# A change to a kernel

A Trainium2 kernel in Tile. Each change is traced through the code before it is run; then its result is given, and at the end why.

## The inputs

From the reference program:

~~~python
D_MODEL = 2048
BATCH = 1
SEQ = 256
DEPTH = 1
MOBA_HEADS = 8
MOBA_HEAD_DIM = 128
MOBA_WIDTH = MOBA_HEADS * MOBA_HEAD_DIM
MOBA_BLOCK = 256
MOBA_TOPK = 3
MOBA_Q_CHUNK = 64
PARTIAL_ROPE_DIM = MOBA_HEAD_DIM // 4
MLA_HEADS = 8
MLA_NOPE_DIM = 128
MLA_ROPE_DIM = 64
MLA_V_DIM = 128
MLA_Q_RANK = 512
MLA_KV_RANK = 256
MLA_WIDTH = MLA_HEADS * MLA_V_DIM
MLA_Q_BLOCK = 128
ROPE_THETA = 500000.0
D_FF = -(-8 * D_MODEL // (3 * 256)) * 256
EPS = 1e-6
N_BRANCHES = 2
IN_SIZES = (MOBA_WIDTH, MOBA_WIDTH, MOBA_WIDTH, MLA_Q_RANK, MLA_KV_RANK, MLA_ROPE_DIM, N_BRANCHES * D_MODEL)
IN_COLS = sum(IN_SIZES)
GLA_HEADS = 4
GLA_DK = 128
GLA_DV = 256
GLA_RANK = 16
GLA_TAU = 16.0
GLA_CHUNK = 64
DIFF_HEADS = 4
DIFF_DQK = 128
DIFF_DV = 2 * DIFF_DQK
Q_BLOCK = 128
D_FF_2 = 5632
CONV_W = 3
GLA_QK = GLA_HEADS * GLA_DK
GLA_V = GLA_HEADS * GLA_DV
DIFF_QK = DIFF_HEADS * 2 * DIFF_DQK
DIFF_V = DIFF_HEADS * DIFF_DV
MIX_WIDTH = GLA_V + DIFF_V
IN_COLS_2 = sum(IN_SPLITS)
def setup_inputs(seed=0):
    out = dict(first_inputs(seed))
    for name, value in second_inputs(seed + 1).items():
        if name != "x":
            out[name + "_2"] = value
    return out
def setup_inputs(seed=0):
    import zlib
    import numpy as np
    out = dict(_drawn_inputs(seed))
    spreads = {}
    factors = {'attn_norm': 5.311,
     'q_norm': 8.0,
     'kv_norm': 8.0,
     'b_alpha_2': 2.754,
     'lambda_q1_2': 8.0,
     'conv_b_2': 4.983,
     'ffn_norm': 8.0}
    for name, (base, spread) in spreads.items():
        noise = np.random.default_rng([zlib.crc32(name.encode()), seed]).standard_normal(out[name].shape)
        drawn = base * np.exp(spread * noise) if base else spread * noise
        out[name] = __import__('jax').numpy.asarray(drawn.astype(out[name].dtype))
    for name, factor in factors.items():
        out[name] = (out[name] * factor).astype(out[name].dtype)
    return out
~~~

## The kernel

This version passes the check below. Parts that the changes do not touch are left out, as marked.

~~~python
import math
from contextlib import ExitStack
import numpy as np
import concourse.bass as bass
import concourse.tile as tile
from concourse import mybir
F32 = mybir.dt.float32
F32R = mybir.dt.float32r
I32 = mybir.dt.int32
MASKT = mybir.dt.int8
AF = mybir.ActivationFunctionType
ALU = mybir.AluOpType
AX = mybir.AxisListType
P = 128
S = 256
D = 2048
KD = D // P
FF = 5632
KF = FF // P
EPS = 1e-6
NEG = -1.0e30
ROPE_THETA = 500000.0
# ... lines 23 to 33 stand in the diff
    return [kts[i:i + 8] for i in range(0, len(kts), 8)]
VA_COLS = ((0, 298), (298, 660), (660, 1024))
DV_COLS = ((0, 330), (330, 676), (676, 1024))
OPS = ("B11", "B22", "t1", "t3", "t2", "B21", "t4")
ROLES = {"B11": 0, "B22": 1, "t1": 2, "t3": 3, "t2": 4, "B21": 5, "t4": 6, "std": 7}
EARLY, LATE = (0, 2, 3, 4), (1, 5, 6, 7)
def group_order(npairs, rest, lead=0):
    rest, out = list(rest)[lead:], list(rest)[:lead]
    for c in range(0, npairs, 2):
# ... lines 43 to 49 stand in the diff
def weight_plan():
    plan, orders = [], {}
    def unit(key, *segs):
        plan.append((key, segs))
    def group(key, w, kts, ranges):
        for c, ch in enumerate(_chunks(kts)):
            unit(key + (c,), (w, ch, ranges))
    def agroup(key, w, ranges):
        for c in range(4):
            unit(key + (c,), (w, list(range(4 * c, 4 * c + 4)), ranges))
    def tgroup(key, w, kts, pairs, col, col2=None, lead=0):
        kts = list(kts)
        w1, w2 = (w, w) if isinstance(w, str) else w
        c1 = [(col, col + 512)]
        col2 = col2 or (col + 512 if isinstance(w, str) else col)
        c2 = [(col2, col2 + 512)]
        rest = [k for k in range(len(kts)) if not any(k in p for p in pairs)]
        for c in range(0, len(pairs), 2):
            pp = pairs[c:c + 2]
            ka, kb = [kts[a] for a, _ in pp], [kts[b] for _, b in pp]
            seg = lambda w, kk, c: [(w, [k], c) for k in kk]
            unit(key + ("pair", c, 0), *seg(w1, ka, c1), *seg(w2, kb, c2))
            unit(key + ("pair", c, 1), *seg(w2, ka, c2), *seg(w1, kb, c1))
        for i in range(0, len(rest), 2):
            unit(key + ("std", i), *[x for k in rest[i:i + 2] for x in ((w1, [kts[k]], c1), (w2, [kts[k]], c2))])
        orders[key] = group_order(len(pairs), rest, lead)
    for c in range(8):
        unit(("lat", c), ("w_in", [2 * c, 2 * c + 1], [(3072, 3840)]))
    def uq(u):
        segs = []
        for g in (2 * u, 2 * u + 1):
# ... lines 81 to 84 left out
            segs.append(("w_uq", [0, 1, 2, 3], rr))
# ... lines 86 to 92 left out
    uq(0)
    gate(0)
    uq(1)
    gate(1)
    unit(("kn",), *[("w_ukv", [0, 1], [(256 * h, 256 * h + 128) for h in (2 * g, 2 * g + 1)]) for g in range(4)])
    unit(("vb",), *[("w_ukv", [0, 1], [(256 * h + 128, 256 * h + 256) for h in range(4 * g, 4 * g + 4)])
                    for g in range(2)])
    for j in range(2, 16):
        if j < 10:
            h = j - 2
            perm = ((0, 16), (32, 48), (16, 32), (48, 128))
            group(("qk", h), "w_in", range(16), [(o + 128 * h + a, o + 128 * h + b) for o in (0, 1024) for a, b in perm])
        gate(j)
    for j in range(16):
        cr = [(128 * j, 128 * j + 128)]
        unit(("br", j), ("w_branch_a", list(range(8)), cr), ("w_branch_b", list(range(8)), cr))
    for g in range(2):
        tgroup(("out", g), "w_out", range(16), OUT_PAIRS, 1024 * g)
    for p, (i0, n) in enumerate(PARTS):
# ... lines 112 to 118 stand in the diff
        group(("gqk", h), "w_in_2", range(16), [(128 * h, 128 * h + 128), (512 + 128 * h, 640 + 128 * h)])
    for h in range(4):
        group(("dq", h), "w_in_2", range(16), [(3088 + 256 * h, 3344 + 256 * h)])
        group(("dk", h), "w_in_2", range(16), [(4112 + 256 * h, 4368 + 256 * h)])
    for g in range(2):
        agroup(("gv", g), "w_in_2", [(1024 + 512 * g, 1536 + 512 * g)])
    for g in range(4):
        group(("gg", g), "w_in_2", range(16), [(2048 + 256 * g, 2304 + 256 * g)])
    for g in range(2):
        tgroup(("wo", g), "w_o_2", list(range(8, 16)) + list(range(8)), WO_PAIRS, 1024 * g)
    for p, (i0, n) in enumerate(PARTS):
# ... lines 130 to 136 stand in the diff
PLAN, ORDERS = weight_plan()
UNIT_OF = {key: i for i, (key, _) in enumerate(PLAN)}
UNIT_COLS = [sum(len(kts) * _width(rr) for _, kts, rr in segs) for _, segs in PLAN]
def stream():
    out, u, seen = [], 0, set()
    while u < len(PLAN):
        key, n = PLAN[u][0], UNIT_COLS[u]
        of = key[:-2] if "std" in key else key[:-3] if "pair" in key else None
        if of in ORDERS:
            if of not in seen:
                seen.add(of)
                i = 0
                for x in ORDERS[of]:
                    if isinstance(x, int):
                        v = UNIT_OF[of + ("std", i // 2 * 2)]
                        out.append((v, 1024 * (i % 2), 1024 * (i % 2) + 1024))
                        i += 1
                    else:
                        v = UNIT_OF[of + ("pair", x[0], 0)]
                        out.append((x[1], v, UNIT_COLS[v] // 2))
        elif key[0] != "lat":
# ... lines 158 to 213 left out
class Acts:
    def __init__(self, items, n):
        self.items, self.n = items, n
    def __len__(self):
        return self.n
    def __getitem__(self, k):
        return self.items[k]
class Prog:
    PUMP_NS = 2400
    ACTIVE = 2
    def __init__(self, tc, t, dbg=None, stop=None):
        self.tc, self.nc, self.t = tc, tc.nc, t
        self.dbg, self.stop = dbg or {}, stop
        self.urgent, self.active, self.queue = [], [], []
# ... lines 228 to 231 left out
        self.live, self.trb = 0, None
        self.map = list(range(8))
        self.one = None
    def add(self, gen, urgent=False):
        t = Task(gen)
        (self.urgent if urgent else self.queue).append(t)
        return t
    def pump(self):
        while len(self.active) < self.ACTIVE and self.queue:
            self.active.append(self.queue.pop(0))
        for t in self.urgent + self.active:
            t.step()
        self.urgent = [t for t in self.urgent if not t.done]
        self.active = [t for t in self.active if not t.done]
    def finish(self, *tasks):
        while not all(t.done for t in tasks):
            self.pump()
    def finish_all(self):
        while self.urgent or self.active or self.queue:
# ... lines 251 to 273 left out
        return self.psp.tile([P, 512], F32, tag=f"bank{i}", name=tag, bufs=1)
    def tmp(self, tag="tmp", bufs=6):
        return self.ringa.tile([P, S], F32, tag=tag, name=tag, bufs=bufs)
    def load(self, *key):
        u = UNIT_OF[key]
        parts, n = [], 0
        while n < UNIT_COLS[u]:
# ... lines 281 to 283 left out
            parts.append((p[1], p[2], wh, wl))
# ... lines 285 to 311 left out
        return self.wp.tile([P, 1024], F32, tag="raw", name="raw", bufs=6)
    def fetch(self):
# ... lines 314 to 316 left out
        if self.live == 6 and p[0] not in ("t3", "t2", "t4"):
# ... lines 318 to 326 left out
        else:
            op, u, n = p
            parts = self.parts.setdefault(u, {})
            if op == "t1":
                parts["B12"] = get(u + 1, 0, n)
            elif op in ("B11", "B22"):
                parts[op] = get(u, 0 if op == "B11" else n, n if op == "B11" else 2 * n)
            elif op == "B21":
                parts[op] = get(u + 1, n, 2 * n)
            raw = None
        self.raws.append((p, raw))
        return True
    def divide(self):
        p, raw = self.raws.pop(0)
        if isinstance(p[0], int):
            n = p[2] - p[1]
        else:
            op, u, n = p
            parts = self.parts[u]
            to, a, b = {"B11": ("B11", 0, 0), "B22": ("B22", 0, 0), "B21": ("B21", 0, 0), "t1": ("B11", "B11", "B12"),
                        "t3": ("B12", "B12", "B22"), "t2": ("B11", "B11", "B22"), "t4": ("B11", "B11", "B21")}[op]
            raw = parts[to]
            if op == "t2":
# ... lines 350 to 352 left out
        wh, wl = self.high(raw, n)
        self.low_due()
        self.due = (wl, raw, wh, n, p[0])
        self.split.append((p, wh, wl))
    def low_due(self):
        if self.due:
            self.low(*self.due[:4])
            if self.due[4] not in ("B11", "t1", "t2", "B22"):
# ... lines 361 to 364 left out
        wp, bufs = (self.wx, self.wxn) if self.wx and self.nhalf % (4 + self.wxn) >= 4 else (self.wp, 4)
        wh = wp.tile([P, 1024], F32R, tag="wh", name="wh", bufs=bufs)
# ... lines 367 to 372 left out
        wh, wl = self.high(raw, n)
        self.low(wl, raw, wh, n)
        return wh, wl
    def load_unit(self, u, cuts=None, between=None):
# ... lines 377 to 379 left out
        for i, (a, b) in enumerate(zip([0] + cuts, cuts)):
            raw = self.raw(b - a)
            self.nc.sync.dma_start(raw[:, :b - a], self.t["w"][u][:, a:b])
            raws.append((a, b, raw))
# ... lines 384 to 386 left out
    def hl(self, src, scale=None):
        nc = self.nc
        o = self.hlp.tile([P, 2, S], F32R, tag="hl", name="hl", bufs=32)
        if scale is None:
            nc.scalar.activation(o[:, 0, :], src, AF.Copy)
            nc.vector.tensor_tensor(o[:, 1, :], src, o[:, 0, :].bitcast(F32), op=ALU.subtract)
        else:
            nc.scalar.activation(o[:, 0, :], src, AF.Copy, scale=scale)
            nc.vector.scalar_tensor_tensor(o[:, 1, :], src, scale, o[:, 0, :].bitcast(F32),
# ... lines 396 to 399 left out
        wh, wl = w
# ... lines 401 to 420 left out
        nc = self.nc
        accs = [self.bank("acc") for _ in range(2)]
        n = len(xs)
        for c in range(n // per):
            get = get_unit(c)
            for kk in range(per):
                k = c * per + kk
                wh, wl = get(kk * width, width)
                for t in range(2):
                    ts = slice(t * P, t * P + P)
                    xh, xl = xs[k][:, 0, ts], xs[k][:, 1, ts]
                    acc = accs[t][:, :width]
                    nc.tensor.matmul(acc, xh, wh, start=(k == 0), stop=False)
                    nc.tensor.matmul(acc, xh, wl, start=False, stop=False)
                    nc.tensor.matmul(acc, xl, wh, start=False, stop=(k == n - 1))
                    self.tick(655 * width // 512)
        return accs
    def joined(self, a, acc):
        if a is None:
# ... lines 440 to 446 stand in the diff
        b1, b2 = xb[:, 0:P], xb[:, P:]
        nc.vector.tensor_tensor(f[:, 0, :], a2, b2, op=ALU.subtract)
# ... lines 449 to 455 stand in the diff
    def group_t(self, key, xs, cs, pairs, early, late, tasks=()):
        nc = self.nc
        b = {}
        place = lambda r: self.psp.tile([P, 512], F32, tag=f"bank{self.map[ROLES[r]]}", name="q", bufs=1)
        self.one = self.map[ROLES["t2"]]
        left = dict.fromkeys(OPS, 3 * len(pairs))
        std = (("B21", "B22"), ("t4", "std"))
        left["std"] = 0
        for r in std[0] + std[1]:
            left[r] += 3 * (len(xs) - 2 * len(pairs))
        total = dict(left)
        def product(r, x, w):
            if r not in b:
                b[r] = place(r)
            for i, j in ((0, 0), (0, 1), (1, 0)):
                nc.tensor.matmul(b[r], x[i], w[j], start=left[r] == total[r], stop=left[r] == 1)
                left[r] -= 1
                self.tick(229)
        t0, t1 = slice(0, P), slice(P, S)
        cut = lambda x, ts: (x[:, 0, ts], x[:, 1, ts])
        for step in ORDERS[key]:
            p, wh, wl = self.take()
            self.fill()
            if isinstance(step, int):
                assert PLAN[p[0]][0][:len(key)] == key, (key, p)
                for t, ts in enumerate((t0, t1)):
                    for m in (1, 0):
                        product(std[t][m], cut(xs[step], ts), [h[:, 512 * m:512 * m + 512] for h in (wh, wl)])
                continue
            c, op = step
            assert p[0] == op and PLAN[p[1]][0] == key + ("pair", c, 0), (key, p)
            if op == "t2":
                self.finish(*tasks)
            for i, (ka, kb) in enumerate(pairs[c:c + 2]):
                w = [h[:, 512 * i:512 * i + 512] for h in (wh, wl)]
                cmb = lambda m: (cs[c + i][:, 0, m, :], cs[c + i][:, 1, m, :])
                x = {"B11": lambda: cut(xs[ka], t0), "B21": lambda: cut(xs[kb], t0), "B22": lambda: cmb(2),
                     "t4": lambda: cut(xs[kb], t1), "t1": lambda: cmb(0), "t2": lambda: cmb(1),
                     "t3": lambda: cmb(3)}[op]()
                product(op, x, w)
            if op == "t4" and not left["t2"]:
                early(b)
                self.one = self.map[ROLES["t3"]]
        late(b)
        self.map = [self.map[i] for i in EARLY + LATE]
        self.one = self.map[ROLES["t2"]]
    def sums(self, b, to=None):
        nc = self.nc
        e, w, v, c = to or [self.fz.tile([P, 512], F32, tag="ft", name="ft", bufs=4) for _ in range(4)]
        nc.scalar.activation(e, b["B11"], AF.Copy)
        nc.vector.tensor_tensor(v, b["t2"], e, op=ALU.subtract)
        nc.vector.tensor_tensor(w, b["t1"], v, op=ALU.add)
        nc.vector.scalar_tensor_tensor(c, b["t3"], -1.0, w, op0=ALU.mult, op1=ALU.add)
        nc.vector.tensor_tensor(v, b["t3"], v, op=ALU.subtract)
        return [e, w, v, c]
    LATE_OF = ("B21", "B22", "t4", "std")
    LATE_IN = (1, 0, 3, 2)
    def blocks(self, h, g):
        return [h[t][:, 1024 * g + 512 * m:1024 * g + 512 * m + 512] for t in range(2) for m in range(2)]
    def residual(self, h, g, new=False):
        nc = self.nc
        at = self.blocks(h, g)
        def early(b):
            if new:
                self.sums(b, at)
                return
            for a, x in zip(at, self.sums(b)):
                nc.vector.tensor_tensor(a, a, x, op=ALU.add)
        def late(b):
            for i in self.LATE_IN:
                nc.vector.tensor_tensor(at[i], b[self.LATE_OF[i]], at[i], op=ALU.add)
        return early, late
    def squares(self, src, ss):
        sq = self.fz.tile([P, 512], F32, tag="sq", name="sq", bufs=1)
        self.nc.scalar.activation(sq, src, AF.Square, accum_out=ss)
    def mean_of(self, ss):
        m = self.small()
# ... lines 533 to 539 stand in the diff
        for _ in range(wait):
            yield
        for i in range(0, n, 2):
            b = self.bank("tr")
            for j in range(2):
                for t in range(2):
                    o = 256 * j + 128 * t
                    self.nc.tensor.transpose(b[:, o:o + P], src[t][:, (i + j) * P:(i + j + 1) * P], self.cst("ident"))
            for j in range(2):
                done(i + j, b[:, 256 * j:256 * j + 256])
            yield
    def sum_halves(self, acc, out=None):
        nc = self.nc
        e = self.tmp("ev", 3)
        nc.scalar.activation(e, acc[:, S:], AF.Copy)
        if out is None:
            out = self.tmp()
        nc.vector.tensor_tensor(out, acc[:, :S], e, op=ALU.add)
        return out
    def evac(self, acc, out, rB, scale=None):
        t = self.sum_halves(acc)
        if scale is None:
            self.nc.vector.tensor_tensor(out, t, rB, op=ALU.mult)
        else:
            self.nc.vector.scalar_tensor_tensor(out, t, scale, rB, op0=ALU.mult, op1=ALU.mult)
# ... lines 565 to 569 left out
    def square(self, src, scale=1.0):
        sq = self.tmp("sq", 2)
        self.nc.scalar.activation(sq, src, AF.Square, scale=scale)
        return sq
    def stat_add(self, acc, src, scale=1.0):
        if acc is None:
            acc = self.tmp("ssq", 2)
            self.nc.scalar.activation(acc, src, AF.Square, scale=scale)
            return acc
        sq = self.square(src, scale)
# ... lines 580 to 610 left out
    def norm(self, res, acc, n, wait=0):
        for _ in range(wait):
            yield
        res.r = self.rsqrt(self.mean_eps(self.stat_sum([acc])[:, 0:2], n))
        yield
        yield
        res.B = self.bcast(res.r)
    def scores(self, pairs, scale, slope=1.0):
# ... lines 619 to 626 left out
        nc.vector.scalar_tensor_tensor(s, b[:, :384], scale, self.amask, op0=ALU.mult, op1=ALU.add)
        nm, l, rl = self.small(), self.small(), self.small()
        tiles = ((0, 128), (128, 384))
# ... lines 630 to 633 left out
        for t, (a, e) in enumerate(tiles):
            nc.scalar.activation(s[:, a:e], s[:, a:e], AF.Exp, scale=slope, bias=nm[:, t:t + 1],
# ... lines 636 to 650 left out
    def softmax_head(self, pairs, scale, v, out):
        nc = self.nc
        p, rl = self.scores(pairs(), scale)
# ... lines 654 to 662 left out
        out.append(self.hl(b[:, :S]))
# ... lines 664 to 666 left out
    def rope_tables(self):
# ... lines 668 to 672 left out
        sn, cs = self.p1.tile([P, 2, S], F32, name="sn"), self.p1.tile([P, 2, S], F32, name="cs")
# ... lines 674 to 696 left out
        nc.scalar.activation(cs, kk, AF.Sin)
        for i in range(2):
            nc.vector.tensor_scalar(sn[:, i, :], sn[:, i, :], self.cst("sgn", i, i + 1), None, op0=ALU.mult)
        self.sn, self.cs = sn, cs
    def rope_mla(self, x, out):
# ... lines 702 to 707 left out
        nc.vector.tensor_tensor(out, x, self.cs[:, 0, :], op=ALU.mult)
        nc.vector.tensor_tensor(out, out, sw, op=ALU.add)
    def rope_moba(self, qk):
# ... lines 711 to 716 left out
        nc.vector.tensor_tensor(qk[0:64], qk[0:64], bc(self.cs), op=ALU.mult)
        nc.vector.tensor_tensor(qk[0:64], qk[0:64], sw, op=ALU.add)
    def block1_mix(self):
# ... lines 720 to 722 left out
        def load_x(c):
            raw = self.hlp.tile([P, 2, S], F32R, tag="hl", name="x", bufs=32).bitcast(F32)
            nc.sync.dma_start(raw, self.t["xT"][:, 2 * c * S:2 * (c + 1) * S].rearrange("p (k t) -> p k t", k=2))
            for k in range(2):
                xs.append(raw[:, k, :])
# ... lines 728 to 731 left out
        for c in range(8):
# ... lines 733 to 740 left out
            for k in kts:
                xh.append(self.hl(xs[k], self.col("attn_norm", k)))
            for k in (kts if c < 6 else range(12, KD) if c == 6 else ()):
                ss = self.stat_add(ss, xs[k])
            if c == 6:
                tx = self.add(self.norm(nx, ss, D), urgent=True)
# ... lines 747 to 752 left out
        def latents(accs, gain):
            hs, st = [], None
            for i, acc in enumerate(accs):
                c = self.evac(acc, self.tmp(), nx.B)
                hs.append(self.hl(c, self.col(gain, i)))
# ... lines 758 to 761 left out
        tq = self.add(self.norm(nq, st, 512, 5), urgent=True)
        ckv, st = latents(accs[4:], "kv_norm")
        tkv = self.add(self.norm(nkv, st, 256, 6), urgent=True)
        vb, va = [[], []], [[t1k("v") for _ in range(4)] for _ in range(2)]
        kr = t1k("kr")
        def va_group(g):
# ... lines 768 to 771 left out
            if g == 0:
                kt = t1k("krt").rearrange("p (t c) -> p t c", t=2)
                for t in range(2):
                    nc.scalar.activation(kt[:, t, :].rearrange("p (i c) -> p i c", i=2),
                                         accs[t][:, 0:64].unsqueeze(1).broadcast_to([P, 2, 64]),
                                         AF.Copy, scale=nx.r[:, t:t + 1])
                self.add(rope_key(kt), urgent=True)
            while a < b:
                e = min(b, (a // S + 1) * S)
                for t in range(2):
                    nc.scalar.activation(va[t][a // S][:, a % S:a % S + e - a], accs[t][:, o:o + e - a], AF.Copy,
                                         scale=nx.r[:, t:t + 1])
# ... lines 784 to 795 left out
        def v_out(dst, accs, r):
            for i in range(2):
                for t in range(2):
                    v = t1k("v")
                    nc.scalar.activation(v, accs[t][:, i * S:(i + 1) * S], AF.Copy, scale=r[:, t:t + 1])
                    dst[t].append(v)
        qn, qr, kn = [], [], []
        def uq(u):
            get = self.load("uq", u)
            for gg in range(2):
# ... lines 806 to 809 left out
                for m in range(2):
                    if u < 2:
                        qn.append(self.evac(accs[m], t1k("qn"), nq.B))
                    else:
                        q0, q1 = t1k("qr0"), t1k("qr")
                        self.evac(accs[m], q0, nq.B)
                        ropes.append(self.add(self.rope_mla(q0, q1)))
                        qr.append(q1)
        def ukv():
            get = self.load("kn")
            for g in range(4):
# ... lines 821 to 824 left out
                for m in range(2):
                    kn.append(self.evac(accs[m], t1k("kn"), nkv.B))
# ... lines 827 to 835 left out
        def gate_group(j):
            accs = self.group_w(("gate", j), xh)
            gates.append([self.evac(accs[m], t1k("gate"), nx.B) for m in range(2)])
        yb, ya, gates = [], [], []
# ... lines 840 to 867 left out
        for j in range(2, 16):
            if j < 10:
                qk_group(j - 2)
            gate_group(j)
        self.finish_all()
        mixed, cm = [], []
        for j in range(16):
            get = self.load("br", j)
            za, zb = gates[j]
            for z in (za, zb):
                nc.scalar.activation(z, z, AF.Sigmoid)
            accs = [self.bank("acc") for _ in range(2)]
            for m, ys in enumerate((ya, yb)):
                for k in range(8):
                    self.mm_w(accs[m], get(1024 * m + 128 * k, 128), ys[k], k == 0, k == 7)
            for m, z in enumerate((za, zb)):
                t = self.sum_halves(accs[m])
                nc.vector.tensor_tensor(z, t, z, op=ALU.mult)
            nc.vector.tensor_tensor(za, za, zb, op=ALU.add)
# ... lines 887 to 893 stand in the diff
        h = [self.hp.tile([P, D], F32, name=f"h{t}") for t in range(2)]
        for t in range(2):
            nc.scalar.dma_start(h[t], self.t["xtok"][:, t * D:(t + 1) * D])
        hn, cs, xg = [], [], {}
        ss = self.ring.tile([P, 2, 4], F32, name="ss", tag="ss", bufs=4)
        def done(j, src):
            hn.append(self.hl(src, self.col("ffn_norm", j)))
            for i, p in enumerate(GU_PAIRS):
                if j in p:
                    x = self.tmp("xg", 3)
                    nc.scalar.activation(x, src, AF.Copy, scale=self.col("ffn_norm", j))
                    xg[j] = x
                    if all(k in xg for k in p):
                        cs.append(self.combos(xg[p[0]], xg[p[1]], self.fz))
        task = None
        for g in range(2):
            early, late = self.residual(h, g)
            self.group_t(("out", g), mixed, cm, OUT_PAIRS, early, late, [task] if task else ())
            for i, a in enumerate(self.blocks(h, g)):
                self.squares(a, ss[:, i // 2, 2 * g + i % 2:2 * g + i % 2 + 1])
            src = [h[t][:, 1024 * g:1024 * g + 1024] for t in range(2)]
            task = self.add(self.turned(src, 8, (lambda g: lambda i, x: done(8 * g + i, x))(g), 2), urgent=True)
        nh = Norm()
        nh.r = self.rsqrt(self.mean_of(ss))
        return h, Acts(hn, KD), cs, nh, task
    def block1_ffn(self, h, hn, cs, nh, th):
        nc = self.nc
# ... lines 921 to 955 stand in the diff
            for g in range(2):
                if last and g:
# ... lines 958 to 964 stand in the diff
                    for i, a in enumerate(self.blocks(h, g)):
                        at = slice(2 * g + i % 2, 2 * g + i % 2 + 1)
                        self.squares(a, sa[:, i // 2, at])
                        nc.vector.tensor_tensor(a, a, gain[:, 512 * (i % 2):512 * (i % 2) + 512], op=ALU.mult)
                        self.squares(a, sb[:, i // 2, at])
                    def done(i, s, g=g):
                        x2.append(self.hl(s, self.col("attn_pre_norm_2", 8 * g + i)))
                    t0 = self.add(self.turned(src, 8, done, 2), urgent=True)
        self.look, self.ahead = 2, False
        self.fill()
        self.one, self.trb = None, (self.nbank + 7) % 8
        n1, n12 = Norm(), Norm()
        n1.r = self.rsqrt(self.mean_of(sa))
        r1sq, ms, m2 = self.small(), self.small(), self.small()
        nc.vector.tensor_tensor(r1sq, n1.r, n1.r, op=ALU.mult)
        nc.vector.reduce_sum(m2, sb, axis=AX.X)
        nc.vector.scalar_tensor_tensor(ms, m2, 1.0 / D, r1sq, op0=ALU.mult, op1=ALU.mult)
        nc.vector.tensor_scalar(ms, ms, EPS, None, op0=ALU.add)
        n12.r = self.small()
        nc.vector.tensor_tensor(n12.r, n1.r, self.rsqrt(ms), op=ALU.mult)
        def factors():
            while not t0.done:
                yield
            n12.B = self.bcast(n12.r)
        return Acts(x2, KD), n1, n12, t0, self.add(factors(), urgent=True)
# ... lines 990 to 1003 left out
    def block2_mix(self, x, nr, tx, tr):
# ... lines 1005 to 1028 left out
        def decay(ga, bT):
# ... lines 1030 to 1042 left out
            for tt in range(2):
                z = self.bank("ms")
                zs.append(z)
# ... lines 1046 to 1049 left out
            nc.scalar.activation(e, e, AF.Exp, scale=-1.0)
# ... lines 1051 to 1060 left out
        def v_group(key, dst, g):
            accs = self.group_a(lambda c: self.load(key, g, c), x, 4)
            self.finish(tr)
            for t in range(2):
                nc.scalar.activation(dst[t][:, 512 * g:512 * g + 512], accs[t], AF.Copy, scale=nr.r[:, t:t + 1])
# ... lines 1066 to 1068 left out
        for g, (a, b) in enumerate(DV_COLS):
# ... lines 1070 to 1073 left out
            for t in range(2):
                if g == 0:
                    nc.scalar.activation(ga[:, t, :], accs[t][:, 0:16], AF.Copy, scale=nr.r[:, t:t + 1])
                nc.scalar.activation(dv[t][:, a:b], accs[t][:, o:n], AF.Copy, scale=nr.r[:, t:t + 1])
# ... lines 1078 to 1098 left out
        def gla_level(n):
# ... lines 1100 to 1131 left out
            nc.scalar.activation(lo, lo, AF.Exp, scale=-1.0)
# ... lines 1133 to 1139 left out
        yd, yg, cw = [], [], []
        def diff(h, q, k):
            yield
            slope = 2.0 ** (-8.0 * (h + 1) / 4)
            p1, rl1 = self.scores(((q[:, 0, :], k[:, 0, :]),), 128.0 ** -0.5 / slope, slope)
            yield
            p2, rl2 = self.scores(((q[:, 1, :], k[:, 1, :]),), 128.0 ** -0.5 / slope, slope)
            ml = self.small()
            nc.vector.tensor_scalar(ml, rl2, lam, None, op0=ALU.mult)
            for t, (a, e) in enumerate(((0, 128), (128, 384))):
                nc.vector.tensor_scalar(p2[:, a:e], p2[:, a:e], ml[:, t:t + 1], None, op0=ALU.mult)
                nc.vector.scalar_tensor_tensor(p1[:, a:e], p1[:, a:e], rl1[:, t:t + 1], p2[:, a:e],
                                               op0=ALU.mult, op1=ALU.subtract)
            yield
            yield
            yield
            pT = self.transp(p1)
            yield
            b = self.bank("ms")
            for d in range(2):
                o = 256 * h + 128 * d
                self.pv(b[:, d * S:(d + 1) * S], dv[0][:, o:o + P], dv[1][:, o:o + P], pT[:, :S], pT[:, S:])
# ... lines 1162 to 1168 stand in the diff
            accs = self.group_w((("dq", "dk")[i % 2], i // 2), x)
            t = pair("dqk")
            for m in range(2):
                self.evac(accs[m], t[:, m, :], nr.B)
            self.add(gla_level(i))
            if i % 2:
                self.add(diff(i // 2, q, t))
            q = t
        gv = [m4("gv") for _ in range(2)]
        v_group("gv", gv, 0)
        v_group("gv", gv, 1)
        gg = self.colt[:, COL_OFF["gla_norm_2"]:COL_OFF["gla_norm_2"] + 2]
        def gla_out(g, go):
            b = self.bank("ms")
            for d in range(2):
                o = 256 * g + 128 * d
                self.pv(b[:, d * S:(d + 1) * S], gv[0][:, o:o + P], gv[1][:, o:o + P], AC[:, g, :], A1[:, g, :])
            yield from self.head_norm(b, gg, go)
        gos = [pair("go") for _ in range(4)]
        tasks = [self.add(gla_out(g, gos[g])) for g in range(4)]
        for g in range(4):
            accs = self.group_w(("gg", g), x)
            zs = []
            for m in range(2):
                z = self.tmp("aux", 5)
                self.evac(accs[m], z, nr.B)
                nc.scalar.activation(z, z, AF.Silu)
                zs.append(z)
            self.finish(tasks[g])
            for m in range(2):
                nc.vector.tensor_tensor(zs[m], gos[g][:, m, :], zs[m], op=ALU.mult)
                yg.append(self.hl(zs[m]))
        self.finish_all()
        return yd + yg, cw
    def block2_out(self, ys, cw, h, n1):
# ... lines 1204 to 1206 left out
        for t in range(2):
            nc.scalar.activation(h[t], h[t], AF.Copy, scale=n1.r[:, t:t + 1])
        self.look, self.ahead = 3, True
        for g in range(2):
            gain = self.row(1, g)
            early, late = self.residual(m, g, new=True)
            self.group_t(("wo", g), ys, cw, WO_PAIRS, early, late)
            at = self.blocks(m, g)
            for i in self.LATE_IN:
                self.squares(at[i], ss[:, i // 2, 2 * g + i % 2:2 * g + i % 2 + 1])
            if g:
                r = self.rsqrt(self.mean_of(ss))
                self.keep_warm(14)
            for i in range(4):
                nc.vector.tensor_tensor(at[i], at[i], gain[:, 512 * (i % 2):512 * (i % 2) + 512], op=ALU.mult)
        xn, cs, xg = [], [], {}
        def done(j, src):
            xn.append(self.hl(src, self.col("ffn_pre_norm_2", j)))
            for p in FI_PAIRS:
                if j in p:
# ... lines 1227 to 1233 stand in the diff
                for t in range(2):
                    nc.vector.scalar_tensor_tensor(h[t][:, at], m[t][:, at], r[:, t:t + 1], h[t][:, at],
                                                   op0=ALU.mult, op1=ALU.add)
                for t in range(2):
                    self.squares(h[t][:, at], sx[:, t, c:c + 1])
                yield from self.turned([h[t][:, at] for t in range(2)], 4, lambda i, x: done(4 * c + i, x), 0)
            nx.r = self.rsqrt(self.mean_of(sx))
        nx = Norm()
        task = self.add(operand(), urgent=True)
        while len(xn) < 2:
            task.step()
        return Acts(xn, KD), cs, nx, task
    def block2_ffn(self, h, xn, cs, nx, tx):
        nc = self.nc
        f = self.m
        self.look = 4
        ss = self.ring.tile([P, 2, 4], F32, name="ss", tag="ss", bufs=4)
        def gated(g, res, acts, ca):
            for i in (0, 2, 1, 3):
                nc.scalar.activation(res[i], res[i], AF.Copy, scale=nx.r[:, i // 2:i // 2 + 1])
            yield
            yield
            ys = {}
            for i in range(4):
                b = self.bank("tr")
                for m in range(2):
                    for t in range(2):
                        o = 256 * m + 128 * t
                        nc.tensor.transpose(b[:, o:o + P], res[2 * t + m][:, P * i:P * i + P], self.cst("ident"))
                au = self.tail.tile([P, 512], F32, tag="au", name="au", bufs=2)
                nc.scalar.activation(au, b, AF.Copy)
                a, u = au[:, :S], au[:, S:]
                j = 4 * g + i
                y = self.tail.tile([P, S], F32, tag="y", name="y", bufs=4)
                nc.scalar.activation(y, a, AF.Identity, scale=self.col("conv_w_2", 88 + j), bias=self.col("conv_b_2", j))
                nc.vector.scalar_tensor_tensor(y[:, 1:], a[:, :S - 1], self.col("conv_w_2", 44 + j), y[:, 1:],
                                               op0=ALU.mult, op1=ALU.add)
                nc.vector.scalar_tensor_tensor(y[:, 2:], a[:, :S - 2], self.col("conv_w_2", j), y[:, 2:],
                                               op0=ALU.mult, op1=ALU.add)
                nc.scalar.activation(y, y, AF.Gelu_apprx_tanh)
                nc.vector.tensor_tensor(y, u, y, op=ALU.mult)
# ... lines 1275 to 1283 stand in the diff
            acts, ca = [], []
            for g in range(i0 // 4, (i0 + n) // 4):
                res = []
                def late(b):
                    for i in (0, 2, 1, 3):
                        nc.vector.tensor_tensor(res[i], b[self.LATE_OF[i]], res[i], op=ALU.add)
                self.group_t(("fi", g), xn, cs, FI_PAIRS, lambda b: res.extend(self.sums(b)), late, [task])
                task = self.add(gated(g, res, acts, ca), urgent=True)
                task.step()
            last = p == len(PARTS) - 1
# ... lines 1294 to 1300 stand in the diff
                        self.squares(at[i], ss[:, i // 2, 2 * g + i % 2:2 * g + i % 2 + 1])
                    if g:
                        r = self.rsqrt(self.mean_of(ss))
                    for i in range(4):
                        nc.vector.tensor_tensor(at[i], at[i], gain[:, 512 * (i % 2):512 * (i % 2) + 512], op=ALU.mult)
        for c in range(4):
            for t in range(2):
                at = slice(512 * c, 512 * c + 512)
                nc.vector.scalar_tensor_tensor(f[t][:, at], f[t][:, at], r[:, t:t + 1], h[t][:, at],
                                               op0=ALU.mult, op1=ALU.add)
                nc.sync.dma_start(self.t["out"][:, t * D + 512 * c:t * D + 512 * c + 512], f[t][:, at])
    def build(self):
        nc, tc, t = self.nc, self.tc, self.t
        with ExitStack() as ctx:
            pool = lambda name, **kw: ctx.enter_context(tc.tile_pool(name=name, bufs=1, **kw))
            cp = pool("cp")
            self.wp = pool("wp")
            self.hlp = pool("hlp")
            self.ring = pool("ring")
# ... lines 1320 to 1329 left out
            self.cb = pool("cb")
            with ExitStack() as c0:
                self.ringa = c0.enter_context(tc.tile_pool(name="ringa", bufs=1))
                with ExitStack() as c1:
                    self.p1 = c1.enter_context(tc.tile_pool(name="p1", bufs=1))
                    self.att = c1.enter_context(tc.tile_pool(name="att1", bufs=1))
                    self.load_mask(0)
                    mixed, cm = self.block1_mix()
                self.hp = ctx.enter_context(tc.tile_pool(name="hp", bufs=1, side="right"))
                with ExitStack() as c2:
                    self.fz = c2.enter_context(tc.tile_pool(name="fz", bufs=1))
                    self.wx, self.wxn = c2.enter_context(tc.tile_pool(name="wx1", bufs=1)), 1
                    h, hn, cs, nh, th = self.block1_out(mixed, cm)
                    x2, n1, n12, tx, tn = self.block1_ffn(h, hn, cs, nh, th)
                with ExitStack() as c3:
# ... lines 1345 to 1347 left out
                    ys, cw = self.block2_mix(x2, n12, tx, tn)
            self.fz = ctx.enter_context(tc.tile_pool(name="fz2", bufs=1))
            self.tail = ctx.enter_context(tc.tile_pool(name="tail", bufs=1))
            self.m = [self.tail.tile([P, D], F32, name=f"m{t}") for t in range(2)]
            self.wx, self.wxn = ctx.enter_context(tc.tile_pool(name="wx", bufs=1)), 1
            xn, cs, nx, tx = self.block2_out(ys, cw, h, n1)
            self.block2_ffn(h, xn, cs, nx, tx)
# ... lines 1355 to 1376 left out
    x = ins["x"].reshape(S, KD, P)
    walpha = np.zeros((64, 512), np.float32)
    walpha[0:16] = ins["w_alpha_up_2"].reshape(16, 512)
    walpha[32] = ins["b_alpha_2"].reshape(512)
    cst, att, masks = constants()
    cols = np.concatenate([ins[n].reshape(c, P).T for n, c in COLS] + [cst], axis=1)
    return {
        "w": w,
        "xT": np.ascontiguousarray(x.transpose(2, 1, 0)).reshape(P, KD * S),
        "pos": ins["positions"].reshape(1, S),
        "cols": np.ascontiguousarray(cols),
        "xtok": np.ascontiguousarray(ins["x"].reshape(2, P, D).transpose(1, 0, 2)).reshape(P, 2 * D),
        "rows": np.stack([ins[n].reshape(D) for n in ("final_norm", "attn_post_norm_2", "ffn_post_norm_2")]),
        "walpha": walpha,
        "att": att,
        "masks": masks,
    }
def unpack(o):
    return np.ascontiguousarray(o.reshape(P, 2, D).transpose(1, 0, 2)).reshape(1, S, D)
# ... lines 1396 to 1402 stand in the diff
        t[name] = nc.dram_tensor(f"in_{name}_dram", a.shape, mybir.dt.from_np(a.dtype), kind="ExternalInput").ap()
    t["out"] = nc.dram_tensor("out_0_dram", (P, KD * S), F32, kind="ExternalOutput").ap()
    with tile.TileContext(nc) as tc:
        Prog(tc, t).build()
    r = _run(nc, [arrays], core_ids=[0])
    return unpack(r.results[0]["out_0_dram"])
~~~

## The check

Each version is built for the chip and then run in the instruction-level simulator with its race detector on. The run must end, and the outputs must be finite and agree with the reference within bounds. A version can fail by a data race, a semaphore race, a deadlock, NaN or inf, wrong values, a read of memory that it has not written, or a refusal by the build. The simulator fills memory that was never written with NaN and refuses most reads of bytes that still belong to an earlier tile. Tile gives a tile its slot at its first write; tiles of one tag take their slots in the order in which the code first writes them, while other ready work may be reordered; a deadlock over slots is found when the kernel is built.

## Change 1, to the kernel above

~~~diff
--- before.py
+++ after.py
@@ -23,11 +23,11 @@
 LAMBDA_INIT = 0.8 - 0.6 * math.exp(-0.3 * 0)
 PARTS = ((0, 16), (16, 16), (32, 12))
 OUT_PAIRS = ((0, 1), (2, 3))
-GU_PAIRS = ((0, 4), (1, 5))
-DOWN_PAIRS = ((0, 1), (2, 3))
+GU_PAIRS = ((0, 1), (2, 3), (4, 5))
+DOWN_PAIRS = ((0, 1), (2, 3), (4, 5))
 WO_PAIRS = ((0, 1), (2, 3))
 FI_PAIRS = ((4, 5), (6, 7))
-FO_PAIRS = ((0, 1), (2, 3))
+FO_PAIRS = ((0, 1), (2, 3), (4, 5))
 UCOLS = 2048
 def _chunks(kts):
     kts = list(kts)
@@ -43,7 +43,7 @@
         for op in OPS:
             if op == "t2" and c == 0:
                 out += [rest.pop(0) for _ in range(3)]
-            elif op in ("t1", "t3", "t2") and c or op == "B21":
+            elif op in ("t1", "t2") and c or op == "B21":
                 out.append(rest.pop(0))
             out.append((c, op))
     return out + rest
@@ -112,7 +112,7 @@
         for g in range(i0 // 4, (i0 + n) // 4):
             tgroup(("gu", g), ("w_gate", "w_up"), range(16), GU_PAIRS, 512 * g)
         for g in range(2):
-            tgroup(("down", p, g), "w_down", range(i0, i0 + n), DOWN_PAIRS, 1024 * g)
+            tgroup(("down", p, g), "w_down", range(i0, i0 + n), DOWN_PAIRS[:n // 5], 1024 * g)
     for g, (a, b) in enumerate(DV_COLS):
         agroup(("dv", g), "w_in_2", ([] if g else [(3072, 3088)]) + [(5136 + a, 5136 + b)])
     for h in range(4):
@@ -130,7 +130,7 @@
         for g in range(i0 // 4, (i0 + n) // 4):
             tgroup(("fi", g), "w_ffn_in_2", range(16), FI_PAIRS, 512 * g, FF + 512 * g, 0 if g else 4)
         for g in range(2):
-            tgroup(("fo", p, g), "w_ffn_out_2", range(i0, i0 + n), FO_PAIRS, 1024 * g)
+            tgroup(("fo", p, g), "w_ffn_out_2", range(i0, i0 + n), FO_PAIRS[:n // 5], 1024 * g)
     return plan, orders
 def _width(ranges):
     return sum((b if a is None else b - a) for a, b in ranges)
@@ -440,7 +440,7 @@
             return acc
         self.nc.vector.tensor_tensor(a, acc, a, op=ALU.add)
         return a
-    def combos(self, xa, xb, pool):
+    def combos(self, xa, xb, pool, bufs=3, tag="combo"):
         nc = self.nc
         f = self.ring.tile([P, 4, P], F32, tag="cmb", name="cmb", bufs=1)
         a1, a2 = xa[:, 0:P], xa[:, P:]
@@ -449,7 +449,7 @@
         nc.vector.tensor_tensor(f[:, 3, :], a1, a2, op=ALU.subtract)
         nc.vector.tensor_tensor(f[:, 1, :], a1, f[:, 0, :], op=ALU.subtract)
         nc.vector.tensor_tensor(f[:, 2, :], b1, f[:, 1, :], op=ALU.subtract)
-        o = pool.tile([P, 2, 4, P], F32R, tag="combo", name="combo", bufs=2)
+        o = pool.tile([P, 2, 4, P], F32R, tag=tag, name="combo", bufs=bufs)
         nc.scalar.activation(o[:, 0], f, AF.Copy)
         nc.vector.tensor_tensor(o[:, 1], f, o[:, 0].bitcast(F32), op=ALU.subtract)
         return o
@@ -533,7 +533,7 @@
         self.nc.vector.reduce_sum(m, ss, axis=AX.X)
         return self.mean_eps(m, D)
     def row(self, i, g):
-        o = self.fz.tile([P, 1024], F32, tag="row", name="row", bufs=2)
+        o = self.fz.tile([P, 1024], F32, tag="row", name="row", bufs=1)
         self.nc.scalar.dma_start(o, self.t["rows"][i:i + 1, 1024 * g:1024 * g + 1024].broadcast_to([P, 1024]))
         return o
     def turned(self, src, n, done, wait):
@@ -887,7 +887,7 @@
             mixed.append(self.hl(za))
             for a, b in OUT_PAIRS:
                 if j == b:
-                    cm.append(self.combos(gates[a][0], za, self.cb))
+                    cm.append(self.combos(gates[a][0], za, self.cb, 2))
         return mixed, cm
     def block1_out(self, mixed, cm):
         nc = self.nc
@@ -921,35 +921,33 @@
         x2 = []
         sa, sb = [self.ring.tile([P, 2, 4], F32, name="ss", tag="ss", bufs=4) for _ in range(2)]
         self.look, self.ahead = 4, True
-        def gated(res, acts, ca):
+        def gated(res, acts, ca, xg):
             z = []
             for t in range(2):
                 g, u = res[2 * t:2 * t + 2]
                 r = nh.r[:, t:t + 1]
-                zt = self.fz.tile([P, 512], F32, tag="z", name="z", bufs=2)
-                nc.scalar.activation(zt, g, AF.Silu, scale=r)
-                nc.vector.scalar_tensor_tensor(zt, u, r, zt, op0=ALU.mult, op1=ALU.mult)
-                z.append(zt)
-            xg = {}
+                nc.scalar.activation(g, g, AF.Silu, scale=r)
+                nc.vector.scalar_tensor_tensor(u, u, r, g, op0=ALU.mult, op1=ALU.mult)
+                z.append(u)
             def done(i, src):
                 j = len(acts)
                 acts.append(self.hl(src))
-                for p in DOWN_PAIRS:
+                for p in DOWN_PAIRS[:n // 5]:
                     if j in p:
                         xg[j] = self.tmp("xg", 3)
                         nc.scalar.activation(xg[j], src, AF.Copy)
                         if all(k in xg for k in p):
-                            ca.append(self.combos(xg[p[0]], xg[p[1]], self.cb))
+                            ca.append(self.combos(xg[p[0]], xg[p[1]], self.fz, tag="act"))
             yield from self.turned(z, 4, done, 3)
         for p, (i0, n) in enumerate(PARTS):
-            acts, ca, task = [], [], th
+            acts, ca, xg, task = [], [], {}, th
             for g in range(i0 // 4, (i0 + n) // 4):
                 sb_ = []
                 def late(b):
                     for i in self.LATE_IN:
                         nc.vector.tensor_tensor(sb_[i], b[self.LATE_OF[i]], sb_[i], op=ALU.add)
                 self.group_t(("gu", g), hn, cs, GU_PAIRS, lambda b: sb_.extend(self.sums(b)), late, [task] if task else ())
-                task = self.add(gated(sb_, acts, ca), urgent=True)
+                task = self.add(gated(sb_, acts, ca, xg), urgent=True)
                 task.step()
             last = p == len(PARTS) - 1
             t0 = task
@@ -958,7 +956,7 @@
                     self.wx, self.look = None, 3
                 early, late = self.residual(h, g)
                 operands = Acts(acts, n)
-                self.group_t(("down", p, g), operands, ca, DOWN_PAIRS, early, late, [t0])
+                self.group_t(("down", p, g), operands, ca, DOWN_PAIRS[:n // 5], early, late, [t0])
                 if last:
                     src = [h[t][:, 1024 * g:1024 * g + 1024] for t in range(2)]
                     gain = self.row(0, g)
@@ -1162,7 +1160,7 @@
             o = pair("do")
             yield from self.head_norm(b, dgain, o)
             if len(cw) < len(WO_PAIRS):
-                cw.append(self.combos(o[:, 0, :], o[:, 1, :], self.cb))
+                cw.append(self.combos(o[:, 0, :], o[:, 1, :], self.cb, 2))
             for d in range(2):
                 yd.append(self.hl(o[:, d, :]))
         for i in range(8):
@@ -1227,7 +1225,7 @@
                     xg[j] = self.tail.tile([P, S], F32, tag="xg", name="xg", bufs=3)
                     nc.scalar.activation(xg[j], src, AF.Copy, scale=self.col("ffn_pre_norm_2", j))
                     if all(k in xg for k in p):
-                        cs.append(self.combos(xg[p[0]], xg[p[1]], self.fz))
+                        cs.append(self.combos(xg[p[0]], xg[p[1]], self.fz, 2))
         def operand():
             for c in range(4):
                 at = slice(512 * c, 512 * c + 512)
@@ -1275,9 +1273,9 @@
                 ys[len(acts)] = y
                 k = len(acts)
                 acts.append(self.hl(y))
-                for p in FO_PAIRS:
+                for p in FO_PAIRS[:n // 5]:
                     if k == p[1]:
-                        ca.append(self.combos(ys[p[0]], y, self.cb))
+                        ca.append(self.combos(ys[p[0]], y, self.tail))
                 yield
         task = tx
         for p, (i0, n) in enumerate(PARTS):
@@ -1294,7 +1292,7 @@
             for g in range(2):
                 gain = self.row(2, g) if last else None
                 early, late = self.residual(f, g, new=p == 0)
-                self.group_t(("fo", p, g), Acts(acts, n), ca, FO_PAIRS, early, late, [task])
+                self.group_t(("fo", p, g), Acts(acts, n), ca, FO_PAIRS[:n // 5], early, late, [task])
                 if last:
                     at = self.blocks(f, g)
                     for i in self.LATE_IN:
@@ -1396,7 +1394,7 @@
 def kernel(**inputs):
     import concourse.bacc as _bacc
     from concourse.bass_utils import run_bass_kernel_spmd as _run
-    nc = _bacc.Bacc("TRN2", target_bir_lowering=False, num_devices=1, dynamic_dma_scratch_size=2048)
+    nc = _bacc.Bacc("TRN2", target_bir_lowering=False, num_devices=1, dynamic_dma_scratch_size=1024)
     arrays, t = {}, {}
     for name, a in pack(inputs).items():
         arrays[f"in_{name}_dram"] = a
~~~

### Trace

1. The hunks, in order.
 - GU_PAIRS, DOWN_PAIRS and FO_PAIRS grow from two to three pairs, and GU_PAIRS now takes adjacent tiles.
 - `group_order`: for c > 0 no plain tile is popped before "t3".
 - `weight_plan`: down and fo use `[:n // 5]`.
 - `combos` gains `bufs` and `tag`; its default is three slots.
 - `row`: one slot instead of two.
 - `block1_mix`: cm keeps 2 slots in cb.
 - `block1_ffn`: the z tiles go, SiLU works in place on the `ft` tiles, `xg` is shared per part, and ca moves to fz under tag "act".
 - Block 2: cw gets 2 slots in cb, cs 2 in fz, ca 3 in tail.
 - DMA scratch goes from 2048 to 1024.

2. Plan shapes. `n // 5` is 3 for n=16 and 2 for n=12. Three pairs leave 10 plain tiles. At c=0 three are popped before t2 and one before B21. At c=2 one each is popped before t1, t2 and B21. That totals 7, and 3 trail through `return out + rest`. For n=12 there are two pairs and 8 plain tiles, of which 4 are popped. No pop meets an empty list. Ten is even, so each std unit holds two tiles of 1024 columns, as `i // 2 * 2` addresses them.

3. Does the odd third pair break the unit? For c=2, `pairs[2:4]` has one entry, so each pair unit is 1024 columns and `UNIT_COLS[v] // 2` is 512. `fetch` reads B11 at 0:512, B22 at 512:1024, and B12 and B21 from unit u+1 likewise. `group_t` enumerates one pair, so it reads only `h[:, 0:512]`. Nothing reads columns 512:1024 of that half tile. This closes on the loop bound.

4. PSUM accumulation. `left` starts at 9 for B11, t1, t2 and t3. B21, B22, t4 and std get 30 more from 10 plain tiles of 3 matmuls, giving 39, 39, 39 and 30. Start fires when `left == total`, and stop at 1. After t4 of c=0, left["t2"] is 3, so `early` is skipped; after t4 of c=2 it is 0 and `early` runs once. By then t1 and t3 are finished too. Each role has its own bank, so one group's start flag does not clear another's written bits; the Trainium skill's PSUM page makes that clear a whole-bank effect.

5. `self.one` names the t2 bank while t2 may already be placed, now for longer (c=0 to c=2). Could a task take that bank meanwhile? `self.finish(*tasks)` precedes t2's first product and covers th, the gated task or t0. No other task is queued before the last `group_t` in the printed FFN lines, so none asks for it.

6. Are plain tiles available before they are read? In gu the first plain tiles were 2, 3, 6; now they are 6, 7, 8. Tile 8 belongs to th, which was only queued at the end of `block1_out`. Before tile 8 the ticks are four products of 6 matmuls (24 × 229 = 5496 ns) plus tiles 6 and 7 (24 × 229 = 5496 ns), together 10992. At PUMP_NS 2400 that is four pumps. `turned` with wait 2 yields twice, so the third pump, near 7200, appends hn[8] and hn[9]. hn[8] exists. The body of `tick` is left out, but the printed constant leaves a pump to spare.

7. Down operands. With n=16 the tiles before t2 are 0 to 8. Acts 0..11 were completed by t2 of the fourth gu group, and 12..15 complete at down's own t2. With n=12, acts 0..7 exist and tiles 0..6 are read first. cs[2] or ca[2] is first read at c=2. Pair (4,5) lies within the second gated group, so it exists. fo behaves the same; ys[4] and y 5 belong to one call. The late-bound `n` in `done` is still the right one, because `finish` at down g=0 precedes the next part.

8. In-place SiLU. `g` becomes silu(g·r) and `u` becomes u·r·g; both are `ft` tiles, and `u` is kept until the transposes. The next `sums` needs four `ft` slots. It runs in `early`, after t2 of that group, where the gated task is finished, so the last reader precedes the first new write in code order. The ScalarE and VectorE operands are SBUF fp32 at equal shape, with output exactly on its input. No slot cycle.

9. Combo slots. fz "combo" holds 3 cs tiles written before the first gu and kept for the whole FFN. "act" holds 3; those of the next part are first written during its second gu group, after down g=1 of the previous part. cb holds two cm, then two cw. tail holds up to three ca per part, reused after fo g=1. The `xg` ring of 3 is consumed pairwise since all pairs are adjacent.

10. `row` with one slot. Each new `row` call comes after the multiplies that used the previous gain, in all three users. The ACT-queue DMA waits on DVE multiplies that themselves wait only for earlier work such as the squares of the blocks they overwrite, so no cycle forms.

11. Raw tiles. Within c=2 the order B11, B22, plain, t1, t3, plain, t2, plain, B21, t4 holds at most B11, B22 and B12 across a plain tile, below six slots; plain halves free themselves. The release lines 361 to 364 are left out.

12. Space. A combo tile is 4096 bytes. In the first FFN: +4096 for combo, +12288 for act, −4096 for row, −4096 for z, net +8192. At the end: +12288 −4096, also +8192. The scratch gives back 1024 if counted per partition. The visible large pools come near 218 KiB of 224, with wl and the constant pools in left-out lines. The exact total cannot be formed. No printed DMA is issued from GpSimd, so a smaller descriptor ring starves nothing visible.

13. Weighing. The algebra, slot order and operand timing all close. The riskiest new access is hn[8] before t2, closed by the third pump of `turned(..., 2)`. The remaining exposure is the 8 KiB growth in two phases. The forecast is a pass, with a build refusal for space as the main alternative.

Verdict before the run: it passes the check (chance of passing: 71 in 100).

### Result

The version passed the check. It also gave the right result on a Trainium2 chip.

## Why change 1 passed

A near version deadlocked:

~~~text
DeadlockException: Deadlock detected!
Tile row_12441 (needed by I-12442, InstDMACopy from kernel.py::537) is waiting for a slot of tag 'row' (without tag= or offset=, a tile's tag is its name) of pool 'fz' (bufs=1); all of that tag's slots are held by row_12128.
Tile tr_6018 (needed by I-6019, InstMatmult from kernel.py::547) is waiting for a slot of tag 'bank1' of pool 'psp' (bufs=1); all of that tag's slots are held by tr_5974.
Tile xg_5982 (needed by I-5983, InstActivation from kernel.py::904) is waiting for a slot of tag 'xg' (without tag= or offset=, a tile's tag is its name) of pool 'ringa' (bufs=3); all of that tag's slots are held by xg_5918, xg_5923, xg_5952.
[cut]
~~~

From that version to this one:

~~~diff
--- before.py
+++ after.py
@@ -24,5 +24,5 @@
 PARTS = ((0, 16), (16, 16), (32, 12))
 OUT_PAIRS = ((0, 1), (2, 3))
-GU_PAIRS = ((0, 4), (1, 5), (2, 6))
+GU_PAIRS = ((0, 1), (2, 3), (4, 5))
 DOWN_PAIRS = ((0, 1), (2, 3), (4, 5))
 WO_PAIRS = ((0, 1), (2, 3))
~~~

The place most easily broken is the `xg` ring in `block1_out`, outside the diff: `x = self.tmp("xg", 3)`. Its `done` runs for j in rising order, and a pair's two tiles are released only by `cs.append(self.combos(xg[p[0]], xg[p[1]], self.fz))`, once both exist. With `GU_PAIRS = ((0, 1), (2, 3), (4, 5))` tile 0 waits only for tile 1, so at most two slots are held.

The near version differs only in `((0, 4), (1, 5), (2, 6))`. Tiles 0, 1 and 2 fill the three slots. Tile 4 needs a fourth, and the first combination that would free one, (0, 4), reads tile 4. The message shows this: `xg_5982` waits in pool `ringa` while `xg_5918`, `xg_5923` and `xg_5952` hold all three slots. `tr_6018` waiting for `bank1`, held by `tr_5974`, is likely the knock-on of that stuck copy, and the `row` wait likely lies further downstream. The message is cut.

The kernel before the change had `((0, 4), (1, 5))`: tiles 0 and 1 held, tile 4 in the third slot, an exact fit. The deciding rule, slots being held until their last reader, comes from the message and the code.

The trace in hindsight. The forecast was right. Step 9 closed the real risk in one clause, "consumed pairwise since all pairs are adjacent"; step 13 ranked hn[8] as riskiest instead, and no run tests that ranking. Step 7 is false in "the tiles before t2 are 0 to 8": for n=16 they are 0 to 3 and 6 to 8, since 4 and 5 belong to the c=2 pair; its conclusion stands. Step 12's "near 218 KiB of 224" is a guess with no sum shown; its net growth of 8192 bytes recounts correctly, and the pass settles the space doubt. Steps 6 and 11 rested on left-out lines, the `tick` body and the release lines; the pass settles both for this version.

To carry over. When a change regroups which tiles are combined in pairs, walk the producer in index order and count the first members held open, plus the tile now arriving, against the `bufs` of their tag. Three pairs whose first members all come before any partner need four slots where adjacent partners need two.
